# A change to a kernel

A Trainium2 kernel in Tile for eight cores. Each change is traced through the code before it is run; then its result is given, and at the end why.

## The inputs

From the reference program:

~~~python
D_MODEL = 1024
BATCH = 1
SEQ = 512
DEPTH = 2
DA_HEADS = 4
DA_QK_DIM = 64
DA_V_DIM = 2 * DA_QK_DIM
RET_HEADS = 4
RET_QK_DIM = 64
RET_V_DIM = 64
RET_CHUNK = 128
SC_WIDTH = 256
SC_GROUPS = 4
CONV_W = 3
D_FF = 2816
REL_BUCKETS = 32
REL_MAX_DIST = 128
ROPE_THETA = 10000.0
Q_BLOCK = 128
EPS = 1e-6
N_BRANCH = 3
DA_QK_W = DA_HEADS * 2 * DA_QK_DIM
DA_V_W = DA_HEADS * DA_V_DIM
RET_QK_W = RET_HEADS * RET_QK_DIM
RET_V_W = RET_HEADS * RET_V_DIM
IN_SPLITS = (DA_QK_W, DA_QK_W, DA_V_W,
             RET_QK_W, RET_QK_W, RET_V_W, RET_V_W,
             SC_WIDTH, SC_WIDTH, SC_WIDTH,
             N_BRANCH * D_MODEL)
IN_WIDTH = 2 * DA_QK_W + DA_V_W + 2 * RET_QK_W + 2 * RET_V_W + 3 * SC_WIDTH + N_BRANCH * D_MODEL
kernel_name = "hybrid_gated_diffattn_retention_shortconv"
_drawn_inputs = setup_float32
def setup_float32(seed: int = 0) -> dict:
    key = jax.random.key(0)
    ks = jax.random.split(key, 24)
    f32 = jnp.float32
    nrm = lambda k, shape, s: jax.random.normal(k, shape, f32) * s
    gain = lambda k, shape: 1.0 + 0.05 * jax.random.normal(k, shape, f32)
    return {
        "x": nrm(ks[0], (BATCH, SEQ, D_MODEL), 1.0),
        "rel_bias": nrm(ks[1], (REL_BUCKETS, DA_HEADS), 0.5),
        "norm_mix_g": gain(ks[2], (DEPTH, D_MODEL)),
        "w_in": nrm(ks[3], (DEPTH, D_MODEL, IN_WIDTH), D_MODEL ** -0.5),
        "b_gate": nrm(ks[4], (DEPTH, N_BRANCH * D_MODEL), 0.02),
        "da_q_norm_g": gain(ks[5], (DEPTH, DA_QK_DIM)),
        "da_k_norm_g": gain(ks[6], (DEPTH, DA_QK_DIM)),
        "da_lambda": nrm(ks[7], (DEPTH, 4, DA_QK_DIM), 0.1),
        "da_subln_g": gain(ks[8], (DEPTH, DA_V_DIM)),
        "ret_norm_g": gain(ks[9], (DEPTH, RET_V_DIM)),
        "sc_conv_w": nrm(ks[10], (DEPTH, CONV_W, SC_WIDTH), CONV_W ** -0.5),
        "sc_conv_b": nrm(ks[11], (DEPTH, SC_WIDTH), 0.02),
        "w_branch_da": nrm(ks[12], (DEPTH, DA_V_W, D_MODEL), DA_V_W ** -0.5),
        "w_branch_ret": nrm(ks[13], (DEPTH, RET_V_W, D_MODEL), RET_V_W ** -0.5),
        "w_branch_sc": nrm(ks[14], (DEPTH, SC_WIDTH, D_MODEL), SC_WIDTH ** -0.5),
        "w_out": nrm(ks[15], (DEPTH, D_MODEL, D_MODEL), 0.5 * D_MODEL ** -0.5),
        "norm_ffn_g": gain(ks[16], (DEPTH, D_MODEL)),
        "w_ffn_in": nrm(ks[17], (DEPTH, D_MODEL, 2 * D_FF), D_MODEL ** -0.5),
        "ffn_conv_w": nrm(ks[18], (DEPTH, CONV_W, D_FF), CONV_W ** -0.5),
        "ffn_conv_b": nrm(ks[19], (DEPTH, D_FF), 0.02),
        "w_ffn_out": nrm(ks[20], (DEPTH, D_FF, D_MODEL), 0.5 * D_FF ** -0.5),
    }
def setup_float32(seed=0):
    import zlib
    import numpy as np
    out = dict(_drawn_inputs(seed))
    spreads = {}
    factors = {'b_gate': 8.0,
     'da_q_norm_g': 3.538,
     'da_k_norm_g': 3.935,
     'da_subln_g': 3.94,
     'ret_norm_g': 4.405,
     'sc_conv_b': 7.136,
     'ffn_conv_b': 7.273}
    for name, (base, spread) in spreads.items():
        noise = np.random.default_rng([zlib.crc32(name.encode()), seed]).standard_normal(out[name].shape)
        drawn = base * np.exp(spread * noise) if base else spread * noise
        out[name] = __import__('jax').numpy.asarray(drawn.astype(out[name].dtype))
    for name, factor in factors.items():
        out[name] = (out[name] * factor).astype(out[name].dtype)
    return out
def setup_inputs():
    return {k: jnp.asarray(v).astype(jnp.bfloat16) for k, v in setup_float32(0).items()}
~~~

## The kernel

This version passes the check below. Parts that the changes do not touch are left out, as marked.

~~~python
import math
import numpy as np
import ml_dtypes
import concourse.bass as bass
from concourse import mybir
G8 = [list(range(8))]
AF = mybir.ActivationFunctionType
ALU = mybir.AluOpType
AX = mybir.AxisListType
BF = mybir.dt.bfloat16
F32 = mybir.dt.float32
HF = mybir.dt.float16
S, D, FF = 512, 1024, 2816
H = 2
TH = 4 // H
RW = 16 * TH
NG = 128 // RW
CW = D // NG
JB = CW // 128
NS = TH * 128
EW = 128 // NG
VW = 32 // NG
OW = EW + 2 * VW
EPS = 1e-6
PRIO = {
# ... lines 26 to 34 left out
    "rg": ((1.71, 8.1), (0.73, 5.62)),
    "sc": ((9.43, 4.09), (9.43, 4.09)),
    "ffn": ((10.46, 10.26), (10.46, 12.22)),
    "bulk": ((4.13, 7.38), (4.13, 6.83)),
    "gates": ((15.1, 8.74), (10.69, 8.74)),
}
FT = [(0, 128), (128, 128), (256, 96)]
def input_shard_spec():
    c8 = ("core_a", "core_b", "hbm")
    return {
        "rel_bias": (None, ("core_a", "core_b")),
        "sc_conv_w": (None, None, c8),
        "sc_conv_b": (None, c8),
        "ffn_conv_w": (None, None, c8),
        "ffn_conv_b": (None, c8),
        "w_ffn_out": (None, c8, None),
    }
def _bucket(n):
    nf = np.maximum(n, 1).astype(np.float32)
    large = 16 + (np.log(nf / np.float32(16)) / np.float32(math.log(8.0)) * np.float32(16)).astype(np.int32)
    return np.where(n < 16, n, np.minimum(large, 31))
# ... lines 56 to 81 left out
def kernel(tc, ins, outs):
    nc = tc.nc
    P, SP = nc.gpsimd, nc.sync
    class InOrder:
        def __init__(self, engine):
            self.engine, self.last = engine, None
        def __getattr__(self, name):
            f = getattr(self.engine, name)
            if name in ("dma_start", "partition_id"):
                return f
            def call(*args, **kw):
                inst = f(*args, **kw)
                if self.last is not None:
                    tc.add_manual_dep(inst.ins, self.last, mybir.DependencyInfo(mybir.DependencyClass.NoSync, mybir.DependencyReason.DATA), reason="issue order")
                self.last = inst.ins.name
                return inst
            return call
    V, A, T = InOrder(nc.vector), InOrder(nc.scalar), InOrder(nc.tensor)
    pid = SP.partition_id()
    tb = {k: nc.inline_tensor(v, name="tab_" + k) for k, v in _tables().items()}
    scratch = nc.dram_tensor("toep", [128, 640], BF)
    def coll(out, in_, kind, pat, stream, **sizes):
        with tc.collective(replica_groups=G8, shared_outs=[out], sems=1, stream=stream) as cc:
            (recv,) = cc.sems
            inc = cc.remote_dma_broadcast_einops(out, in_, remote_sem=recv, sizes=sizes or None, **{kind: pat})
            cc.wait_inc(recv, inc, acquire=[out])
    from contextlib import ExitStack
    with ExitStack() as es:
        cp = es.enter_context(tc.sbuf_pool(name="const", bufs=1))
# ... lines 111 to 118 left out
        xs = ap_.tile([64, D], BF, name="xs")
# ... lines 120 to 122 left out
        xr = [ap_.tile([128, CW], F32, name=f"xr{hf}") for hf in range(H)]
        idh = cp.tile([128, 128], HF, name="idh")
        A.dma_start(out=idh[:], in_=tb["idh"][:, :])
        vr = cp.tile([32, 128], BF, name="vr")
        A.dma_start(out=vr[0:16, :], in_=ins["norm_mix_g"].rearrange("l (k p) -> (l k) p", p=128))
        A.dma_start(out=vr[16:32, :], in_=ins["norm_ffn_g"].rearrange("l (k p) -> (l k) p", p=128))
        ones = cp.tile([1, 128], BF, name="ones")
        V.memset(ones[:], 1.0)
        mhalf = cp.tile([128, 8], F32, name="mhalf")
        V.memset(mhalf[:], -0.5)
        epsc = cp.tile([128, 1], F32, name="epsc")
        V.memset(epsc[:], EPS)
        warm = cp.tile([1, 1], F32, name="warm")
        A.preload_act_table_set("natural_log_exp_and_others")
        A.activation(warm[:], epsc[0:1, :], AF.Ln)
        idn = cp.tile([128, 128], BF, name="idn")
        V.tensor_copy(idn[:], idh[:])
        sel = cp.tile([128, 128], F32, name="sel")
        gcol = cp.tile([128, 32], F32, name="gcol")
        p_ = pt.tile([128, 512], BF, tag="tr", name="p_")
# ... lines 143 to 145 left out
        cs = cp.tile([128, 4, 128], HF, name="cs")
        dec = cp.tile([128, 512], BF, name="dec")
        qr = cp.tile([4, 64], BF, name="qr")
        scr = cp.tile([8, 32], BF, name="scr")
        fcr = cp.tile([8, 352], BF, name="fcr")
        lam_r = cp.tile([128, 2, 4, 64], BF, name="lam_r")
        bg = cp.tile([1, 2, 3, 128], BF, name="bg")
        gdaf = cp.tile([128, 2, 128], BF, name="gdaf")
        gref = cp.tile([128, 2, 64], BF, name="gref")
        rb = cp.tile([33, 1], BF, name="rb")
        oh = cp.tile([33, 640], BF, name="oh")
        rbb = cp.tile([33, 128], BF, name="rbb")
        tv = cp.tile([128, 640], BF, name="tv")
        Bt = cp.tile([128, 512], BF, name="Bt")
        qcol = cp.tile([64, 4], F32, name="qcol")
        qsc = cp.tile([128, 2], F32, name="qsc")
        sccol = cp.tile([32, 8], F32, name="sccol")
        fcol = cp.tile([128, 3, 8], F32, name="fcol")
        lp = cp.tile([128, 2, 2, 64], F32, name="lp")
        ls = cp.tile([128, 2, 2], F32, name="ls")
        nlam = cp.tile([128, 2], F32, name="nlam")
        gdas = cp.tile([128, 2, EW], F32, name="gdas")
        gres = cp.tile([128, 2, 2, VW], F32, name="gres")
        def consts_dma():
            V.memset(rb[32:33, :], -1e30)
            P.dma_start(out=rb[0:32, :], in_=ins["rel_bias"][:, :])
            P.dma_start(out=oh[:], in_=tb["oh"][:, :])
            P.dma_start(out=cs[:], in_=tb["cs"][:, :, :])
            P.dma_start(out=qr[0:2, :], in_=ins["da_q_norm_g"][:, :])
            P.dma_start(out=qr[2:4, :], in_=ins["da_k_norm_g"][:, :])
            P.dma_start(out=scr[0:6, :], in_=ins["sc_conv_w"].rearrange("l k c -> (l k) c"))
            P.dma_start(out=scr[6:8, :], in_=ins["sc_conv_b"][:, :])
        def consts_attn():
            V.tensor_copy(rbb[:], rb[:, 0:1].to_broadcast([33, 128]))
            pv = pb.tile([128, 2, 512], F32, tag="big", name="pv")
# ... lines 181 to 186 left out
            p_ = pt.tile([128, 512], BF, tag="tr", name="p_")
# ... lines 188 to 191 left out
            p_ = pt.tile([128, 512], BF, tag="tr", name="p_")
            T.transpose(p_[0:32, 0:8], scr[:], idn[0:8, 0:8])
            V.tensor_copy(sccol[:], p_[0:32, 0:8])
        def late_dma():
            SP.dma_start(out=fcr[0:6, :], in_=ins["ffn_conv_w"].rearrange("l k c -> (l k) c"))
            SP.dma_start(out=fcr[6:8, :], in_=ins["ffn_conv_b"][:, :])
            SP.dma_start(out=lam_r[:], in_=ins["da_lambda"].rearrange("l f d -> (l f d)").partition_broadcast(128).rearrange("p (l f d) -> p l f d", l=2, f=4))
            SP.dma_start(out=gdaf[:], in_=ins["da_subln_g"].rearrange("l d -> (l d)").partition_broadcast(128).rearrange("p (l d) -> p l d", l=2))
            SP.dma_start(out=gref[:], in_=ins["ret_norm_g"].rearrange("l d -> (l d)").partition_broadcast(128).rearrange("p (l d) -> p l d", l=2))
            SP.dma_start(out=sel[:], in_=tb["sel"][:, :])
        def consts_late():
            for i, (c0, cn) in enumerate(FT):
                yield "T", 0.1, {"acq": "tr"}
                p_ = pt.tile([128, 512], BF, tag="tr", name="p_")
# ... lines 206 to 222 left out
        gs = [ap_.tile([128, 2 + S], BF, name=f"gs{i}") for i in range(3)]
        for i in range(3):
            V.memset(gs[i][:, 0:2], 0.0)
        cx = ap_.tile([32, 2 + S], F32, name="cx")
        V.memset(cx[:, 0:2], 0.0)
        W = {}
        loads = []
        def load(out, in_, after=None):
            inst = SP.dma_start(out=out, in_=in_)
            if after:
                tc.add_manual_dep(inst.ins, after, mybir.DependencyInfo(mybir.DependencyClass.Sync, mybir.DependencyReason.DATA), reason="exchange first")
            depth = 3 if len(loads) > 23 else 7
            if len(loads) >= depth:
                tc.add_manual_dep(inst.ins, loads[-depth], mybir.DependencyInfo(mybir.DependencyClass.Sync, mybir.DependencyReason.DATA), reason="load depth")
            loads.append(inst.ins.name)
        def load_in(l, part, half=None):
            h = pid // 2
            if part == 0 and not half:
                W["in", l] = wp.tile([128, 8, 928], BF, tag="w_in", name="w_in")
# ... lines 242 to 257 left out
        def load_mid(l, part):
            if part == 0:
                wda = wp.tile([128, NG, D], BF, tag="w_da", name="w_da")
# ... lines 261 to 263 left out
                wre = wp.tile([8 * VW, NG, D], BF, tag="w_re", name="w_re")
# ... lines 265 to 267 left out
                wsc = wp.tile([128, 2, D], BF, tag="w_sc", name="w_sc")
                s = ins["w_branch_sc"][l].rearrange("(r w p) c -> r p w c", r=8, w=2)
                for r in range(8):
                    load(out=wsc[r * 16:(r + 1) * 16], in_=s[r])
                W["da", l], W["re", l], W["sc", l] = wda, wre, wsc
            else:
                wo = wp.tile([128, NG, JB, D], BF, tag="w_o", name="w_o")
# ... lines 275 to 280 left out
        def load_ffn(l):
            wf = wp.tile([128, 8, 704], BF, tag="w_f", name="w_f")
            src = ins["w_ffn_in"][l].rearrange("(k p) c -> p k c", p=128)
            for k in range(0, 8, 4):
                load(out=wf[:, k:k + 4, 0:352], in_=src[:, k:k + 4, bass.ds(pid * 352, 352)])
                load(out=wf[:, k:k + 4, 352:704], in_=src[:, k:k + 4, bass.ds(FF + pid * 352, 352)])
            w2 = wp.tile([128, 3, D], BF, tag="w_f2", name="w_f2")
            for i, (c0, cn) in enumerate(FT):
                load(out=w2[0:cn, i, :], in_=ins["w_ffn_out"][l, c0:c0 + cn, :])
            W["f", l], W["f2", l] = wf, w2
        HOP = {"T": 0.3, "V": 0.2, "A": 0.2, "P": 0.2}
        free = {"T": 0.0, "V": 0.0, "A": 0.0, "P": 0.0}
        slots = {"big": [0.0], "at": [0.0] * 3, "mx": [0.0], "tr": [0.0] * 2}
        done = {}
        tasks = []
        def prio(kind, l, hf):
            return PRIO[kind][l][hf]
        class Task:
            def __init__(self, key, gen, prio, at=0.0):
                self.key, self.gen, self.prio = key, gen, prio
                self.ready, self.engine = at, None
                self.ask = None
                self.step()
            def step(self):
                try:
                    self.ask = next(self.gen)
                except StopIteration:
                    self.ask = None
                    done[self.key] = self.ready
        def spawn(key, gen, prio, at=0.0):
            task = Task(key, gen, prio, at)
            if task.ask is not None:
                tasks.append(task)
            after(key) if task.ask is None else None
            return task
        clock = [0.0]
        TICK = 3.413
        columns = {}
        def pe_time(start, cost):
            now, left = start, cost / 0.5128
            while left > 1e-6:
                k = int(now / TICK)
                rate = 0.5128 if columns.get(k - 1, 0.0) >= 3.06 else 0.8333
                n = min(left, ((k + 1) * TICK - now) / rate + 1e-6)
                columns[k] = columns.get(k, 0.0) + n
                now += n * rate
                left -= n
            return now
        def drive():
            while tasks:
                best = None
                for n, task in enumerate(tasks):
                    ask = task.ask
                    if ask[0] == "W":
                        if any(k not in done for k in ask[1]):
                            continue
                        est = max([task.ready] + [done[k] + ask[2] for k in ask[1]])
                    else:
                        est = task.ready + (HOP[ask[0]] if ask[0] != task.engine else 0.0)
                        est = max(est, free[ask[0]])
                        if len(ask) > 2 and "acq" in ask[2]:
                            have = slots[ask[2]["acq"]]
                            if not have:
                                continue
                            est = max(est, min(have) + HOP["T"])
                    k = (est, task.prio, n)
                    if best is None or k < best[0]:
                        best = (k, task)
                (est, _, _), task = best
                ask = task.ask
                clock[0] = est
                if ask[0] == "W":
                    task.ready, task.engine = est, None
                    task.step()
                else:
                    opt = ask[2] if len(ask) > 2 else {}
                    if "acq" in opt:
                        have = slots[opt["acq"]]
                        have.remove(min(have))
                    end = pe_time(est, ask[1]) if ask[0] == "T" else est + ask[1]
                    free[ask[0]] = end
                    task.ready, task.engine = end, ask[0]
                    if "rel" in opt:
                        slots[opt["rel"]].append(end)
                    task.step()
                if task.ask is None:
                    tasks.remove(task)
                    after(task.key)
        hT = {}
        got = {}
        kv = {}
        frs = {}
        def gather(hf, hs, key):
            ht = ap_.tile([128, 8 * TH, 8, 16], HF, tag=f"hT{key}{hf}", name=f"hT{key}{hf}")
            with tc.collective(replica_groups=G8, shared_outs=[ht[:]], sems=2, stream=f"h{hf}") as cc:
                incs = []
                for recv, m in zip(cc.sems, (0, 4 * TH)):
                    incs.append(cc.remote_dma_broadcast_einops(ht[:, m:m + 4 * TH], hs[:, m:m + 4 * TH], remote_sem=recv, repeat="R p m a -> S p m R a"))
                for recv, inc, m in zip(cc.sems, incs, (0, 4 * TH)):
                    cc.wait_inc(recv, inc, acquire=[ht[:, m:m + 4 * TH]])
            return ht
        def first_norm():
            junk = wk.tile([64, 512], F32, tag="junk0", bufs=1, name="junk0")
            junk2 = wk.tile([64, 512], F32, tag="junk1", bufs=1, name="junk1")
            ss = sm.tile([128, 1], F32, tag="ss", name="ss")
            sv = sm.tile([128, 1], F32, tag="sv", name="sv")
            A.activation(junk[:, 0:512], xs[:, 0:512], AF.Square, scale=1.0 / 32, accum_out=ss[0:64])
            V.scalar_tensor_tensor(junk2[:], xs[:, 512:1024], 1.0 / D, xs[:, 512:1024], ALU.mult, ALU.mult, accum_out=sv[0:64])
            V.tensor_scalar(sv[0:64], sv[0:64], EPS, None, ALU.add)
            rs = sm.tile([128, 1], F32, tag="rs", name="rs")
            A.activation(rs[0:64], ss[0:64], AF.Ln, bias=sv[0:64])
            A.activation(rs[0:64], rs[0:64], AF.Exp, scale=-0.5)
            hb = wk.tile([64, D], HF, tag="hb0", bufs=1, name="hb0")
            A.preload_act_table_set("exp_and_others")
            V.tensor_scalar(hb[:], xs[:], rs[0:64], None, ALU.mult)
            tp = pt.tile([128, 512], HF, tag="tr", name="tp0")
            for j in range(8):
                T.transpose(tp[:, j * 64:(j + 1) * 64], hb[:, j * 128:(j + 1) * 128], idh[0:64, 0:64])
            for hf in range(H):
                if hf:
                    yield
                hs = wk.tile([128, 8, RW], HF, tag="hs", name="hs")
                V.tensor_tensor(
                    hs[:], tp[:].rearrange("p (k w) -> p k w", k=8)[:, :, hf * RW:(hf + 1) * RW],
                    gcol[:, 0:8].unsqueeze(2).to_broadcast([128, 8, RW]), ALU.mult,
                )
                hT["a", 0, hf] = gather(hf, hs[:].rearrange("p k (t a) -> p (k t) a", a=16), "a")
        def norm_and_gather(l, hf, gbase, key):
            x = xr[hf]
            yield "A", 0.4
            junk = wk.tile([128, CW], F32, tag="junk", name="junk")
            ss = sm.tile([128, 1], F32, tag="ss", name="ss")
            A.activation(junk[:], x[:], AF.Square, scale=1.0 / 32, accum_out=ss[:])
            yield "T", 0.25, {"acq": "tr"}
            pm = pt.tile([128, 512], F32, tag="tr", name="pm")
            T.matmul(pm[:, 0:1], lhsT=sel[:], rhs=ss[:], start=True, stop=True)
            yield "V", 0.07, {"rel": "tr"}
            ms = sm.tile([128, 1], F32, tag="ms", name="ms")
            V.tensor_scalar(ms[:], pm[:, 0:1], EPS, None, ALU.add)
            yield "P", 0.5
            rs = sm.tile([128, 1], F32, tag="rs", name="rs")
            P.tensor_tensor(rs[:], ms[:], mhalf[:, 0:1], ALU.pow)
            yield "V", 0.27
            hb = wk.tile([128, CW], HF, tag="hb", name="hb")
            V.tensor_scalar(hb[:], x[:], rs[:], None, ALU.mult)
            yield "T", 0.2, {"acq": "tr"}
            tp = pt.tile([128, 512], HF, tag="tr", name="tp")
            for j in range(JB):
                T.transpose(tp[:, j * 128:(j + 1) * 128], hb[:, j * 128:(j + 1) * 128], idh[:])
            yield "V", 0.34, {"rel": "tr"}
            hs = wk.tile([128, 8, RW], HF, tag="hs", name="hs")
            V.tensor_tensor(
                hs[:].rearrange("p (n j) w -> p j n w", n=NG),
                tp[:, 0:JB * 128].rearrange("p (j n w) -> p j n w", j=JB, n=NG),
                gcol[:, gbase:gbase + 8].rearrange("p (n j) -> p j n", n=NG).unsqueeze(3).to_broadcast([128, JB, NG, RW]),
                ALU.mult,
            )
            hT[key, l, hf] = gather(hf, hs[:].rearrange("p k (t a) -> p (k t) a", a=16), key)
        def h_rhs(ht, k):
            return ht[:, k * TH:(k + 1) * TH].rearrange("p t r a -> p (t r a)")
        def h_lhs(ht, k, t):
            return ht[:, k * TH + t].rearrange("p r a -> p (r a)")
        def bulk(l, hf):
            if l:
                yield "W", [("add", 0, hf)], 2.2
                yield "W", [("add", 0, hf), ("ffn", 0, 1)] + ([("bulk", 1, 0)] if hf else []), 0.0
            elif hf:
                yield "W", [("bulk", 0, 0)], 0.0
            w = W["in", l]
            ht = hT["a", l, hf]
            split = (l, hf) == (0, 1)
            tags = ("mx", "at") if split else ("big", None)
            prs = []
            order = [(t, k) for t in range(TH) for k in range(8)]
            if (l, hf) == (0, 0):
                order.sort(key=lambda tk: tk[1] // 4)
            if 1:
                for t, k in order:
                    if k % 2 == 0:
                        yield "T", 0.46, ({"acq": tags[t]} if k == 0 and tags[t] else {})
                    if (t, k) == (0, 0):
                        if hf == 0:
                            kv["k", l] = ap_.tile([128, S], HF, tag="kT", name="kT")
                            kv["v", l] = ap_.tile([128, 4, 160], BF, tag="vall", name="vall")
                        osd = wk.tile([128, NG, TH, OW], BF, tag="osd", name="osd")
                        got["osd", l, hf] = osd
                        if not split:
                            pr = pb.tile([128, 2, 512], F32, tag="big", name="pr")
                            prs = [(pr[:], 0, "big")]
                    if split and k == 0:
                        pr = (pa if t else px_).tile([128, 1, 512], F32, tag=tags[t], name="pr1")
                        prs.append((pr[:], t, tags[t]))
                    T.matmul(pr[:, 0 if split else t, 0:448], lhsT=h_lhs(ht, k, t), rhs=w[:, k, 0:448], start=k == 0, stop=k == 7)
            spawn(("qk", l, hf), qk_part(l, hf, prs, osd), prio("qk", l, hf), free["T"])
            yield "T", 1.05, {"acq": "at"}
            psc = pa.tile([128, 512], F32, tag="at", name="psc")
            for k in range(8):
                T.matmul(psc[0:96, 0:NS], lhsT=w[:, k, 448:544], rhs=h_rhs(ht, k), start=k == 0, stop=k == 7)
            spawn(("sc", l, hf), sc_part(l, hf, psc), prio("sc", l, hf), free["T"])
        def gates(l, hf):
            yield "W", [("bulk", l, hf)] + ([("gates", l, 0)] if hf else []), 0.0
            if (l, hf) == (0, 0):
                yield "W", [("gate weights",)], 0.0
            w = W["in", l]
            ht = hT["a", l, hf]
            osg = wk.tile([128, NG, TH, 3 * EW], BF, tag="osg", name="osg")
            for t in range(TH):
                for k in range(8):
                    if k % 2 == 0:
                        yield "T", 0.6 if k == 0 else 0.4, ({"acq": "at"} if k == 0 else {})
                    if k == 0:
                        pg = pa.tile([128, 512], F32, tag="at", name="pg")
                        T.matmul(pg[:, 0:384], lhsT=ones[:], rhs=bg[0:1, l].rearrange("p b c -> p (b c)"), start=True, stop=False)
                    T.matmul(pg[:, 0:384], lhsT=h_lhs(ht, k, t), rhs=w[:, k, 544:928], start=False, stop=k == 7)
                spawn(("gate", l, hf, t), gate_part(l, hf, osg, pg, t), prio("gate", l, hf), free["T"])
        def gate_part(l, hf, osg, pg, t):
            yield "A", 0.4, {"rel": "at"}
            A.activation(
                osg[:, :, t, :].rearrange("p n (b c) -> p n b c", b=3),
                pg[:, 0:384].rearrange("p (b n c) -> p n b c", b=3, n=NG), AF.Tanh, scale=0.5,
            )
            if t == TH - 1:
                yield "W", [("gate", l, hf, 0)], 0.0
                org = ap_.tile([128, 8, 3 * EW], BF, tag=f"org{hf}", name=f"org{hf}")
                coll(org[:], osg[:].rearrange("p n t c -> p (n t) c"), "rearrange", "R (S a) m c -> S (m a) R c", f"g{hf}", a=16)
                got["org", l, hf] = org
        def qk_part(l, hf, prs, osd):
            vall = kv["v", l]
            parts = [(pr[:, :, 0:256].rearrange("p t (x c) -> p t x c", x=2), pr, slice(t0, t0 + TH // len(prs))) for pr, t0, _ in prs]
            k_ = len(prs)
            d = lambda full: full / k_ + 0.1 * (k_ > 1)
            sq = wk.tile([128, TH, 2, 64], F32, tag="sq", name="sq")
            for qk, pr, ts in parts:
                yield "A", d(0.27)
                A.activation(sq[:, ts], qk[:, :, :, 0:64], AF.Square, scale=0.125)
            yield "V", 0.4
            ss = sm.tile([128, TH * 2], F32, tag="qss", name="qss")
            V.reduce_sum(ss[:].rearrange("p (t x) -> p t x", x=2), sq[:], axis=AX.X)
            V.tensor_scalar(ss[:], ss[:], EPS, None, ALU.add)
            yield "P", 0.0
            rs = sm.tile([128, TH * 2], F32, tag="qrs", name="qrs")
            P.tensor_tensor(rs[:], ss[:], mhalf[:, 0:TH * 2], ALU.pow)
            rt = wk.tile([128, TH, 32], F32, tag="rt", name="rt")
            for qk, pr, ts in parts:
                yield "A", d(0.32)
                A.copy(vall[:, hf * TH + ts.start:hf * TH + ts.stop, :], pr[:, :, 256:416])
                yield "A", d(0.1)
                A.activation(rt[:, ts], pr[:, :, 416:448], AF.Tanh, scale=0.5)
            qkb = wk.tile([128, TH, 2, 128], HF, tag="qkb", name="qkb")
            ct = cs[:, hf * TH:(hf + 1) * TH, :]
            ra = wk.tile([128, TH, 2, 64], F32, tag="ra", name="ra")
            rb_ = wk.tile([128, TH, 2, 64], F32, tag="rb_", name="rb_")
            for qk, pr, ts in parts:
                n = ts.stop - ts.start
                yield "V", d(0.34)
                V.tensor_tensor(ra[:, ts], qk[:, :, :, 64:128], ct[:, ts, 0:64].unsqueeze(2).to_broadcast([128, n, 2, 64]), ALU.mult)
                yield "V", d(0.4)
                V.tensor_tensor(rb_[:, ts, :, 0:32], qk[:, :, :, 96:128], ct[:, ts, 64:96].unsqueeze(2).to_broadcast([128, n, 2, 32]), ALU.mult)
                V.tensor_tensor(rb_[:, ts, :, 32:64], qk[:, :, :, 64:96], ct[:, ts, 96:128].unsqueeze(2).to_broadcast([128, n, 2, 32]), ALU.mult)
            for qk, pr, ts in parts:
                n = ts.stop - ts.start
                yield "V", d(0.34)
                V.tensor_tensor(
                    qkb[:, ts, :, 0:64], qk[:, :, :, 0:64],
                    rs[:].rearrange("p (t x) -> p t x", x=2)[:, ts].unsqueeze(3).to_broadcast([128, n, 2, 64]), ALU.mult,
                )
            yield "V", 0.34
            V.tensor_tensor(qkb[:, :, :, 64:128], ra[:], rb_[:], ALU.add)
            got["qkb", l, hf] = qkb
            spawn(("rg", l, hf), rg_part(osd, rt, prs), prio("rg", l, hf), free["V"])
        def rg_part(osd, rt, prs):
            for pr, t0, tag in prs:
                yield "V", 0.2 / len(prs), {"rel": tag}
                for t in range(TH // len(prs)):
                    V.scalar_tensor_tensor(
                        osd[:, :, t0 + t, EW + VW:EW + 2 * VW], rt[:, t0 + t, :].rearrange("p (n e) -> p n e", n=NG), 1.0,
                        pr[:, t, 416:448].rearrange("p (n e) -> p n e", n=NG), ALU.add, ALU.mult,
                    )
        def sc_part(l, hf, psc):
            scr3 = [wk.tile([32, NS], F32, tag=f"sc{n}", name=f"sc{n}") for n in range(3)]
            for n in (1, 2, 0):
                yield "A", 0.27, ({} if n else {"rel": "at"})
                A.copy(scr3[n][:], psc[n * 32:(n + 1) * 32, 0:NS])
            yield "V", 0.34
            o0 = hf * NS
            V.tensor_tensor(cx[:, 2 + o0:2 + o0 + NS], scr3[2][:], scr3[1][:], ALU.mult)
            yield "A", 0.27
            sy = wk.tile([32, NS], F32, tag="sy", name="sy")
            wc = lambda k: sccol[:, l * 3 + k:l * 3 + k + 1]
            A.activation(sy[:], cx[:, 2 + o0:2 + o0 + NS], AF.Identity, bias=sccol[:, 6 + l:7 + l], scale=wc(2))
            yield "V", 0.4
            V.scalar_tensor_tensor(sy[:], cx[:, 1 + o0:1 + o0 + NS], wc(1), sy[:], ALU.mult, ALU.add)
            yield "V", 0.4
            V.scalar_tensor_tensor(sy[:], cx[:, o0:o0 + NS], wc(0), sy[:], ALU.mult, ALU.add)
            yield "V", 0.4
            scs = wk.tile([32, 8, RW], BF, tag="scs", name="scs")
            for t in range(TH):
                V.tensor_tensor(
                    scs[:, :, t * 16:(t + 1) * 16],
                    scr3[0][:, t * 128:(t + 1) * 128].rearrange("p (s a) -> p s a", a=16),
                    sy[:, t * 128:(t + 1) * 128].rearrange("p (s a) -> p s a", a=16), ALU.mult,
                )
            scT = ap_.tile([128, 2, RW], BF, tag=f"scT{hf}", name=f"scT{hf}")
            coll(scT[:], scs[:], "rearrange", "R (w p) S c -> S (R p) w c", f"s{hf}", w=2)
            got["scT", l, hf] = scT
        def att(l, hf):
            yield "W", [("qk", l, hf)] + ([("kT", l, 0)] if hf else []), 0.0
            osd, qkb = got["osd", l, hf], got["qkb", l, hf]
            kT, vall = kv["k", l], kv["v", l]
            yield "T", 0.27, {"acq": "tr"}
            tq = pt.tile([128, 512], HF, tag="tr", name="tq")
            for x in range(2):
                for t in range(TH):
                    T.transpose(tq[:, x * NS + t * 128:x * NS + (t + 1) * 128], qkb[:, t, x, :], idh[:])
            yield "V", 0.26
            qT = wk.tile([128, NS], HF, tag="qT", name="qT")
            V.tensor_scalar(qT[:], tq[:, 0:NS], qsc[:, l:l + 1], None, ALU.mult)
            yield "A", 0.26, {"rel": "tr"}
            A.copy(kT[:, hf * NS:(hf + 1) * NS], tq[:, NS:2 * NS])
            done["kT", l, hf] = free["A"]
            rl = sm.tile([128, TH], F32, tag="rl", name="rl")
            po = {}
            for t in range(TH):
                spawn(("soft", l, hf, t), soft(l, hf, t, qT, kT, vall, rl, osd), prio("soft", l, hf), max(free["V"], free["A"]))
            rT = wk.tile([128, 4, NS], BF, tag="rT", name="rT")
            for j in range((hf + 1) * TH):
                t0 = max(0, j - hf * TH)
                n = NS - t0 * 128
                f0 = (hf * TH + t0 - j) * 128
                yield "T", n * 0.00052, {"acq": "at"}
                ps = pa.tile([128, 512], F32, tag="at", name="psr")
                T.matmul(ps[:, 0:n], lhsT=kT[64:128, j * 128:(j + 1) * 128], rhs=qT[64:128, t0 * 128:NS], start=True, stop=True)
                yield "V", 0.34 if n > 128 else 0.2, {"rel": "at"}
                V.tensor_tensor(rT[:, j, t0 * 128:NS], ps[:, 0:n], dec[:, f0:f0 + n], ALU.mult)
            yield "T", 0.1 + 0.1 * hf, {"acq": "at"}
            po = pa.tile([128, TH, 32], F32, tag="at", name="por")
            for t in range(TH):
                i = hf * TH + t
                for j in range(i + 1):
                    T.matmul(po[:, t, :], lhsT=rT[:, j, t * 128:(t + 1) * 128], rhs=vall[:, j, 128:160], start=j == 0, stop=j == i)
            yield "A", 0.15, {"rel": "at"}
            for t in range(TH):
                A.copy(osd[:, :, t, EW:EW + VW], po[:, t, :].rearrange("p (n e) -> p n e", n=NG))
            yield "W", [("soft", l, hf, 0), ("soft", l, hf, 1), ("rg", l, hf)], 0.0
            orx = ap_.tile([128, 8, OW], BF, tag=f"orx{hf}", name=f"orx{hf}")
            coll(orx[:], osd[:].rearrange("p n t c -> p (n t) c"), "rearrange", "R (S a) m c -> S (m a) R c", f"o{hf}", a=16)
            got["orx", l, hf] = orx
        def soft(l, hf, t, qT, kT, vall, rl, osd):
            i = hf * TH + t
            nk = (i + 1) * 128
            yield "T", 0.13 * (i + 1), {"acq": "at"}
            ps = pa.tile([128, 512], F32, tag="at", name="ps")
            T.matmul(ps[:, 0:nk], lhsT=idn[:], rhs=Bt[:, 512 - nk:512], start=True, stop=False)
            T.matmul(ps[:, 0:nk], lhsT=qT[0:64, t * 128:(t + 1) * 128], rhs=kT[0:64, 0:nk], start=False, stop=True)
            yield "V", 0.1 + 0.12 * (i + 1)
            nm = sm.tile([128, 1], F32, tag="nm", bufs=6, name="nm")
            V.tensor_reduce(nm[:], ps[:, 0:nk], axis=AX.X, op=ALU.max, negate=True)
            yield "A", 0.3 + 0.09 * (i + 1), {"rel": "at"}
            pe = wk.tile([128, 512], HF, tag="pe", bufs=4, name="pe")
            A.activation(pe[:, 0:nk], ps[:, 0:nk], AF.Exp, bias=nm[:], accum_out=rl[:, t:t + 1])
            yield "T", 0.07 * (i + 1), {"acq": "tr"}
            tp = pt.tile([128, 512], HF, tag="tr", name="tpe")
            for j in range(i + 1):
                T.transpose(tp[:, j * 128:(j + 1) * 128], pe[:, j * 128:(j + 1) * 128], idh[:])
            e = "V" if t == 0 else "A"
            yield e, 0.08 + 0.09 * (i + 1), {"rel": "tr"}
            pT = wk.tile([128, 512], HF, tag="pT", bufs=4, name="pT")
            if t == 0:
                V.tensor_copy(pT[:, 0:nk], tp[:, 0:nk])
            else:
                A.copy(pT[:, 0:nk], tp[:, 0:nk])
            yield "V", 0.06
            V.reciprocal(rl[:, t:t + 1], rl[:, t:t + 1])
            yield "T", 0.07 * (i + 1), {"acq": "at"}
            po = pa.tile([128, 128], F32, tag="at", name="po")
            for j in range(i + 1):
                T.matmul(po[:], lhsT=pT[:, j * 128:(j + 1) * 128], rhs=vall[:, j, 0:128], start=j == 0, stop=j == i)
            yield "V", 0.14, {"rel": "at"}
            V.tensor_scalar(osd[:, :, t, 0:EW], po[:].rearrange("p (n e) -> p n e", n=NG), rl[:, t:t + 1], None, ALU.mult)
        def mix(l, hf):
            yield "W", [("att", l, hf)], 1.8
            yield "W", [("late",)], 0.0
            orx = got["orx", l, hf]
            yield "A", 0.16
            o5 = orx[:].rearrange("p (h m) c -> p h m c", m=2)
            sr = wk.tile([128, 8, VW], F32, tag="osr", name="osr")
            A.activation(sr[:], orx[:, :, EW:EW + VW], AF.Square, scale=0.125)
            yield "V", 0.27
            a = wk.tile([128, 4, EW], F32, tag="oa", name="oa")
            V.scalar_tensor_tensor(a[:], o5[:, :, 1, 0:EW], nlam[:, l:l + 1], o5[:, :, 0, 0:EW], ALU.mult, ALU.add)
            yield "A", 0.2
            sq = wk.tile([128, 4, EW], F32, tag="osq", name="osq")
            ss = sm.tile([128, 8], F32, tag="oss", name="oss")
# ... lines 674 to 678 left out
            pm = pt.tile([128, 512], F32, tag="tr", name="pm2")
            T.matmul(pm[:, 0:8], lhsT=sel[:], rhs=ss[:], start=True, stop=True)
            yield "V", 0.07, {"rel": "tr"}
            ms = sm.tile([128, 8], F32, tag="oms", name="oms")
            V.tensor_scalar(ms[:], pm[:, 0:8], EPS, None, ALU.add)
            yield "P", 0.0
            rs = sm.tile([128, 8], F32, tag="ors", name="ors")
            P.tensor_tensor(rs[:], ms[:], mhalf[:], ALU.pow)
            powered = free["P"] + 1.65
            yield "V", 0.5
            V.tensor_tensor(a[:], a[:], gdas[:, l, :].unsqueeze(1).to_broadcast([128, 4, EW]), ALU.mult)
            rg = wk.tile([128, 4, 2 * VW], F32, tag="org", name="org")
# ... lines 691 to 694 left out
            V.tensor_tensor(rg[:].rearrange("p h (m c) -> p (h m) c", m=2), rg[:].rearrange("p h (m c) -> p (h m) c", m=2), orx[:, :, EW + VW:EW + 2 * VW], ALU.mult)
            done["pow", l, hf] = powered
            yield "W", [("pow", l, hf)], 0.0
            yield "W", [("sc", l, hf), ("gate", l, hf, 1)], 2.3
            yield "V", 0.34
            an = wk.tile([128, 4, EW], HF, tag="oan", name="oan")
            V.tensor_tensor(an[:], a[:], rs[:, 0:4].unsqueeze(2).to_broadcast([128, 4, EW]), ALU.mult)
            rn = wk.tile([128, 4, 2 * VW], HF, tag="orn", name="orn")
            V.tensor_tensor(rn[:], rg[:], rs[:, 4:8].unsqueeze(2).to_broadcast([128, 4, 2 * VW]), ALU.mult)
            yield "T", 0.2, {"acq": "tr"}
            tp = pt.tile([128, 512], HF, tag="tr", name="tpo")
            T.transpose(tp[:, 0:128], an[:].rearrange("p h e -> p (h e)"), idh[:])
            T.transpose(tp[0:8 * VW, 128:256], rn[:].rearrange("p h e -> p (h e)"), idh[:])
            def wsel(w, k, n):
                return w[:, k, :].rearrange("p (r n c) -> p n r c", n=NG, c=EW)[:, n]
            yield "V", 0.14
            oT = wk.tile([128, 2, 128], HF, tag="oT", name="oT")
            V.tensor_copy(oT[:, 0, :], tp[:, 0:128])
            A.copy(oT[0:8 * VW, 1, :], tp[0:8 * VW, 128:256])
            slots["tr"].append(free["V"])
            free["A"] = max(free["A"], free["V"]) + 0.1
            yield "T", 0.4, {"acq": "tr"}
            scT = got["scT", l, hf]
            z2 = pt.tile([128, 512], F32, tag="tr", name="z2")
            for k in range(2):
                for n in range(NG):
                    T.matmul(z2[n * RW:(n + 1) * RW, 0:CW], lhsT=scT[:, k, :], rhs=wsel(W["sc", l], k, n), start=k == 0, stop=k == 1)
            gt = got["org", l, hf][:].rearrange("p r (b c) -> p r b c", b=3)
            y = [wk.tile([128, CW], HF, tag=f"y{b}", name=f"y{b}") for b in range(3)]
# ... lines 724 to 728 left out
            zz = px_.tile([128, 2, 256], F32, tag="mx", name="zz")
# ... lines 730 to 744 left out
            tp = pt.tile([128, 512], F32, tag="tr", name="tpy")
# ... lines 746 to 749 left out
            yT = wk.tile([128, JB, 128], BF, tag="yT", name="yT")
            V.tensor_copy(yT[:].rearrange("p j w -> p (j w)"), tp[:, 0:JB * 128])
            yield "T", 1.2, {"acq": "mx"}
            px = px_.tile([128, 512], F32, tag="mx", name="px")
# ... lines 754 to 761 left out
            V.scalar_tensor_tensor(xr[hf][:], px[:, 0:CW], 0.5, xr[hf][:], ALU.mult, ALU.add)
            yield from norm_and_gather(l, hf, 16 + l * 8, "b")
        def ffn(l, hf):
            yield "W", [("mix", l, hf)], 2.2
            yield "W", [("gates", l, 1)] + ([("ffn", l, 0)] if hf else []), 0.0
            wf, w2 = W["f", l], W["f2", l]
            ht = hT["b", l, hf]
            aT = wk.tile([128, 3, NS], BF, tag="aT", name="aT")
            for i, (c0, cn) in enumerate(FT):
                gu = []
                for x, base in ((0, 0), (1, 352)):
                    for k in range(8):
                        if k % 4 == 0:
                            yield "T", 0.53, ({"acq": "at"} if k == 0 else {})
                        if k == 0:
                            pu = pa.tile([128, 512], F32, tag="at", name=f"gu{x}")
                            gu.append(pu)
                        T.matmul(pu[0:cn, 0:NS], lhsT=wf[:, k, base + c0:base + c0 + cn], rhs=h_rhs(ht, k), start=k == 0, stop=k == 7)
                    if x == 0:
                        box = {}
                        spawn(("conv", l, hf, i), conv(l, hf, i, gu[0], box), prio("conv", l, hf), free["T"])
                spawn(("act", l, hf, i), swish(l, hf, i, gu[1], box, aT), prio("act", l, hf), free["T"])
            yield "W", [("act", l, hf, 1)], 0.0
            fs = wk.tile([128, NG, TH, CW], BF, tag="fs", name="fs")
            pfs = []
            def out_mm(t, x, i):
                c0, cn = FT[i]
                T.matmul(pfs[t * 2 + x], lhsT=aT[0:cn, i, t * 128:(t + 1) * 128], rhs=w2[0:cn, i, x * 512:(x + 1) * 512], start=i == 0, stop=i == 2)
            for t in range(TH):
                for x in range(2):
                    yield "T", 0.53, {"acq": "at" if t else "big"} if (t or not x) else {}
                    if t == 0 and x == 0:
                        pf = pb.tile([128, 2, 512], F32, tag="big", name="pf")
                        pf0 = pf[:]
                    if t == 1:
                        pf = pa.tile([128, 512], F32, tag="at", name="pfx")
                    pfs.append(pf[:] if t else pf[:, x, :])
                    out_mm(t, x, 0)
                    out_mm(t, x, 1)
            yield "W", [("act", l, hf, 2)], 0.0
            for t in range(TH):
                for x in range(2):
                    yield "T", 0.27
                    out_mm(t, x, 2)
                    if t:
                        spawn(("pf", l, hf, x), evac(fs, pfs[2 + x], x), prio("pf", l, hf), free["T"])
                    elif x:
                        spawn(("pf", l, hf, 2), evac(fs, pf0, 2), prio("pf", l, hf), free["T"])
            yield "W", [("pf", l, hf, x) for x in range(3)], 0.0
            fr = ap_.tile([128, 8, CW], BF, tag=f"fr{hf}", name=f"fr{hf}")
            coll(fr[:], fs[:].rearrange("p n t c -> p (n t) c"), "rearrange", "R (S a) m c -> S (m a) R c", f"f{hf}", a=16)
            frs[hf] = fr
        def evac(fs, pf, x):
            h2 = NG // 2
            if x == 2:
                yield "V", 1.13, {"rel": "big"}
                V.tensor_copy(fs[:, :, 0, :], pf.rearrange("p x (n c) -> p (x n) c", n=h2))
            else:
                yield "A", 0.5, {"rel": "at"}
                A.copy(fs[:, x * h2:(x + 1) * h2, 1, :], pf.rearrange("p (n c) -> p n c", n=h2))
        def conv(l, hf, i, gu, box):
            cn = FT[i][1]
            o0 = hf * NS
            g = gs[i]
            fc = lambda k: fcol[0:cn, i, l * 3 + k:l * 3 + k + 1]
            yield "A", 0.27
            A.copy(g[0:cn, 2 + o0:2 + o0 + NS], gu[0:cn, 0:NS])
            yield "A", 0.4, {"rel": "at"}
            cv = wk.tile([128, NS], F32, tag="cv", name="cv")
            box["cv"] = cv
            A.activation(cv[0:cn, :], gu[0:cn, 0:NS], AF.Identity, bias=fcol[0:cn, i, 6 + l:7 + l], scale=fc(2))
            yield "V", 0.34
            V.scalar_tensor_tensor(cv[0:cn, :], g[0:cn, 1 + o0:1 + o0 + NS], fc(1), cv[0:cn, :], ALU.mult, ALU.add)
            yield "V", 0.34
            V.scalar_tensor_tensor(cv[0:cn, :], g[0:cn, o0:o0 + NS], fc(0), cv[0:cn, :], ALU.mult, ALU.add)
            yield "A", 0.3
            th = wk.tile([128, NS], F32, tag="th", name="th")
            A.activation(th[0:cn, :], cv[0:cn, :], AF.Tanh)
            yield "V", 0.34
            V.scalar_tensor_tensor(th[0:cn, :], th[0:cn, :], 1.0, cv[0:cn, :], ALU.add, ALU.mult)
            box["th"] = th
        def swish(l, hf, i, gu, box, aT):
            cn = FT[i][1]
            yield "W", [("conv", l, hf, i)], 0.0
            yield "V", 0.34, {"rel": "at"}
            V.tensor_tensor(aT[0:cn, i, :], gu[0:cn, 0:NS], box["th"][0:cn, :], ALU.mult)
        def ffn_add(l, hf):
            yield "W", [("ffn", l, hf)], 3.3
            fr = frs[hf]
            yield "T", 1.05, {"acq": "mx"}
            px = px_.tile([128, 512], F32, tag="mx", name="pxf")
            for r in range(8):
                T.matmul(px[:, 0:CW], lhsT=idn[:], rhs=fr[:, r, :], start=r == 0, stop=r == 7)
            yield "V", 0.34, {"rel": "mx"}
            if l == 0:
                V.tensor_tensor(xr[hf][:], px[:, 0:CW], xr[hf][:], ALU.add)
                yield from norm_and_gather(1, hf, 8, "a")
            else:
                final(hf, px)
        o7 = outs[0][0].rearrange("(t p) (n c) -> t p n c", t=4, n=NG)
        def final(hf, px):
            xo = wk.tile([128, CW], BF, tag="xo", name="xo")
            V.tensor_tensor(xo[:], px[:, 0:CW], xr[hf][:], ALU.add)
            fin = ap_.tile([128, 8, CW], BF, tag=f"fr{hf}", name=f"fin{hf}")
            h2 = NG // 2
            with tc.collective(replica_groups=G8, shared_outs=[fin[:]], sems=2, stream=f"f{hf}") as cc:
                incs = []
                for x, recv in enumerate(cc.sems):
                    incs.append(cc.remote_dma_broadcast_einops(
                        fin[:, x * h2 * TH:(x + 1) * h2 * TH], xo[x * 64:(x + 1) * 64], remote_sem=recv, sizes=dict(a=16), repeat="R (m a) c -> S (R a) m c"))
                for x, (recv, inc) in enumerate(zip(cc.sems, incs)):
                    cc.wait_inc(recv, inc, acquire=[fin[:, x * h2 * TH:(x + 1) * h2 * TH]])
            for x in range(2):
                for t in range(TH):
                    (A if t else SP).dma_start(
                        out=o7[hf * TH + t, :, x * h2:(x + 1) * h2],
                        in_=fin[:, x * h2 * TH:(x + 1) * h2 * TH].rearrange("p (n t) c -> t p n c", t=TH)[t],
                    )
        def load_rows():
            for hf in range(H):
                px = px_.tile([128, 512], F32, tag="mx", name="px0")
                for n in range(NG):
                    T.matmul(px[n * RW:(n + 1) * RW, 0:CW], lhsT=idn[0:64, hf * RW:(hf + 1) * RW], rhs=xs[:, n * CW:(n + 1) * CW], start=True, stop=True)
                V.tensor_copy(xr[hf][:], px[:, 0:CW])
        def after(key):
            if key == ("bulk", 0, 0):
                load_mid(0, 0)
                load_mid(0, 1)
                load_ffn(0)
                spawn(("late",), consts_late(), 3.5, 14.0)
            elif key == ("gates", 0, 1):
                load_in(1, 0)
                load_in(1, 1)
            elif key == ("mix", 0, 1):
                load_mid(1, 0)
                load_mid(1, 1)
            elif key == ("ffn", 0, 1):
                load_ffn(1)
        consts_dma()
        load_in(0, 0, 0)
        norm = first_norm()
        next(norm)
        load_in(0, 0, 4)
        SP.dma_start(out=bg[0:1], in_=ins["b_gate"].rearrange("l (b s c) -> s l b c", b=3, s=8)[bass.ds(pid, 1)])
        load_in(0, 1)
        SP.dma_start(out=dec[:], in_=tb["dec"][bass.ds(pid // 2, 1)])
        consts_attn()
        load_rows()
        next(norm, None)
        late_dma()
        for l in range(2):
            for hf in range(H):
                spawn(("bulk", l, hf), bulk(l, hf), prio("bulk", l, hf))
                spawn(("gates", l, hf), gates(l, hf), prio("gates", l, hf))
                spawn(("att", l, hf), att(l, hf), prio("att", l, hf))
                spawn(("mix", l, hf), mix(l, hf), prio("mix", l, hf))
                spawn(("ffn", l, hf), ffn(l, hf), prio("ffn", l, hf))
                spawn(("add", l, hf), ffn_add(l, hf), prio("add", l, hf))
        done["gate weights",] = 11.0
        drive()
~~~

## The check

Each version is built for the chip and then run in the instruction-level simulator with its race detector on. The run must end, and the outputs must be finite and agree with the reference within bounds. A version can fail by a data race, a semaphore race, a deadlock, NaN or inf, wrong values, a read of memory that it has not written, or a refusal by the build. The simulator fills memory that was never written with NaN and refuses most reads of bytes that still belong to an earlier tile. Tile gives a tile its slot at its first write; tiles of one tag take their slots in the order in which the code first writes them, while other ready work may be reordered; a deadlock over slots is found when the kernel is built.

## Change 1, to the kernel above

~~~diff
--- before.py
+++ after.py
@@ -472,6 +472,14 @@
                         prs.append((pr[:], t, tags[t]))
                     T.matmul(pr[:, 0 if split else t, 0:448], lhsT=h_lhs(ht, k, t), rhs=w[:, k, 0:448], start=k == 0, stop=k == 7)
             spawn(("qk", l, hf), qk_part(l, hf, prs, osd), prio("qk", l, hf), free["T"])
+            if (l, hf) == (0, 0):
+                spawn(("psc", 0, 0), psc_part(l, hf), prio("sc", l, hf), free["T"])
+            else:
+                yield from psc_part(l, hf)
+        def psc_part(l, hf):
+            w, ht = W["in", l], hT["a", l, hf]
+            if (l, hf) == (0, 0):
+                yield "W", [("psc weights",)], 0.0
             yield "T", 1.05, {"acq": "at"}
             psc = pa.tile([128, 512], F32, tag="at", name="psc")
             for k in range(8):
@@ -918,4 +926,5 @@
                 spawn(("ffn", l, hf), ffn(l, hf), prio("ffn", l, hf))
                 spawn(("add", l, hf), ffn_add(l, hf), prio("add", l, hf))
         done["gate weights",] = 11.0
+        done["psc weights",] = 7.0
         drive()
~~~

### Trace

1. Hunks.
 - Hunk 1, for (0,0) only, moves the `psc` acquisition, its eight matmuls and the `sc` spawn from `bulk` into a task `("psc",0,0)`. The other three halves use `yield from`. It touches tag "at", `w[:, k, 448:544]`, `ht`, and through `sc_part` the buffer `cx`.
 - Hunk 2 adds `done["psc weights",] = 7.0`.

2. Names and shapes. `psc_part` rebinds `w` and `ht` to the tiles `bulk` used, and the matmul operands are unchanged. `("sc",0,0)` is still spawned and `mix` waits for it. `done["psc weights",]` is set before `drive()`, so the "W" can be met. These close.

3. `bulk(0,0)` now ends before `psc`. Its eight T requests of 0.46 start at 0.3. They need 8 × 0.46/0.5128 = 7.18 columns. Tick 0 gives 3.113/0.8333 = 3.74 at the cold rate, and the other 3.44 take 1.76 warm, so the end is about 5.18. `done["bulk",0,0]` becomes 5.18, and the loads in `after` are issued before the psc matmuls. Those loads use other tags than `w_in`, so the psc weights are not replaced.

4. Which half's `psc` is written first? `bulk(0,1)` waits only on `("bulk",0,0)`, so its T request has est 5.18 + 0.3 = 5.48 and tag "mx" is free. The psc task's "W" gives 7.0, and its T request cannot be earlier than 7.3. `bulk(0,1)` steps at 5.48, 5.94, 6.40 and 6.86, leaving `free["T"]` near 7.32. From there both have est equal to `free["T"]`, because the continuing task pays no hop. The tie falls to priority: bulk(0,1) has 7.38 and psc has `prio("sc",0,0)` = 9.43, so bulk wins. It wins each later tie too, including its own `yield "T", 1.05, {"acq": "at"}`, where both face the same slot list. The half-1 psc is therefore emitted first, at about 9.2 to 10.2, and the half-0 one follows no earlier than that.

5. Does order between the halves matter? In `sc_part`, half 0 writes `cx[:, 2:258]` and half 1 writes `cx[:, 258:514]`. Half 1 then reads `cx[:, 1 + o0:...]` from column 257 and `cx[:, o0:...]` from column 256. Columns 256 and 257 belong to half 0. The only other printed write is `V.memset(cx[:, 0:2], 0.0)`. No "W" in `sc_part` names `("sc", l, 0)`. Before the change, `bulk(0,1)` could not start until half 0's psc was written.

6. Can half 0 still write `cx` before half 1 reads it? Half 1's `sc` task starts about 1.05 ahead with priority 4.09. Uncontended: copies 10.4 to 11.2, `cx` write 11.4 to 11.75, `sy` 11.95 to 12.2, first carried read near 12.4. Half 0's psc ends near 11.26, its copies run about 11.45 to 12.3, and its `cx` write lands near 12.5. With half 1 winning the A tie at `sy`, half 0's third copy slips to about 12.53 and its write's request for V to 12.73. Half 1 reads first by a few tenths. The margin is thin. `qk(0,1)` also uses A from about 10.8, and its priority is in the omitted PRIO lines; if it beats `sc`, half 0 could write first.

7. If half 1 reads first, Tile records the later half-0 write as following the read, since dependences come from access history and V is held in emission order by `InOrder`. It is not a race. The `scalar_tensor_tensor` over column 257 takes bytes never written, NaN in the simulator. The NaN passes into `sy`, `scs`, `scT`, then `z2` and the residual rows.

8. Slots. The half-0 psc may take an "at" slot after the split bulk tile and the half-1 psc, which is three tiles. `sc_part` frees psc tiles through A copies that do not depend on the later matmul, and `rg_part` frees the split tile. No cycle appears. PSUM groups begin with `start=k == 0` in their own tiles, so no bank is shared. The two `s0` and `s1` collectives are on separate streams, and their emission order is the same on each core.

9. Forecast: the order of the psc matmuls is reversed for certain by the priorities. Half 1 then probably reads columns 256 and 257 of `cx` before half 0 writes them, and the first thing seen would be NaN from never-written memory. The residual chance of a pass is that A contention lets half 0 catch up in the model's schedule.

Verdict before the run: it produces NaN or inf (chance of passing: 25 in 100).

### Result

The version read memory that it had not written, or went out of bounds.

~~~text
concourse.bass_interp.WorkerFailure: Worker process crashed during simulation: 1 (exit code 1), 2 (exit code 1), 3 (exit code 1), 4 (exit code 1), 5 (exit code 1), 6 (exit code 1), 7 (exit code 1), 8 (exit code 1)
Worker 1 raised RuntimeError: Attempt to read data for sbuf tensor cx_180 (id: 44) accessed memory that's partially uninitialized
(The other workers' errors are in this exception's `raised`, and on stderr.)
~~~

## Trying a fix

Steps 4 to 7 found this: `cx_180`, partially uninitialized on workers 1 to 8, is `cx`, whose columns 256 and 257 half 1 reads too early. Half 1's `sc_part` must wait for `("sc", l, 0)`; at its top, half 0's `psc` stays late and temporaries never overlap.

~~~diff
--- before.py
+++ after.py
@@ -566,4 +566,6 @@
                     )
         def sc_part(l, hf, psc):
+            if hf:
+                yield "W", [("sc", l, 0)], 0.0
             scr3 = [wk.tile([32, NS], F32, tag=f"sc{n}", name=f"sc{n}") for n in range(3)]
             for n in (1, 2, 0):
~~~

Half 0's `cx` write is now emitted before half 1 touches `cx`, so the carried columns are written. The new risk is that half 1's `psc` keeps one of three "at" slots while half 0's `psc` needs another. The other holders release theirs without needing either `sc` task, so the wait can be met. Emission order of other tasks may shift and expose a further unguarded order, which is the smaller risk. Chance of passing: 86 in 100.

The patched version passed the check.

The pass confirms that emitting half 0's `sc` task before half 1's removes the refused read; the patched version was not run on a chip. The patch cures the fault but adds more order than needed: only the carry reads must follow half 0's `cx` write. Half 1's copies and its own `cx` write now also wait for the whole `("sc", l, 0)`, giving up that overlap and holding an "at" slot longer. Whether the wait could move down to just before the carry reads also depends on how many slots `wk` gives the tags `sc0` to `sc2`, which is in left-out lines: with one slot each, half 1 would hold a tile that half 0 needs.

## Why change 1 failed

Tile orders accesses in the order in which the code emits them, so a read emitted before its producer's write gets no dependence on it. In the passing kernel, half 0's psc was emitted before `("bulk", 0, 0)` was done. That head start protected the carry, not a wait. A chip would be harmed: half 1's convolution takes whatever bytes lie there, so its first two positions come out wrong.

The trace in hindsight. The cause was right, but the predicted first symptom was not. Steps 4 to 6 decided it: recounted, `bulk(0,1)` starts at 5.48, reaches 7.32 after four slices and 9.16 after eight, so half 1's psc ends near 10.21. Half 1 first reads the carry near 12.47 and half 0 asks for V for its write near 12.74. These counts leave out `att(0,0)`, which asks for T near 8.99, and `qk(0,1)`, which asks for A again near 10.83; the priorities of both are in left-out lines.

Step 9 is false in "the first thing seen would be NaN from never-written memory": the simulator refused the partially uninitialized read of `cx` itself. Step 7's account of NaN passing into `sy`, `scs` and `scT` was therefore never reached.

Step 6 rested on the unprinted `qk` priority. The result settles that doubt: half 0 did not catch up in time.

To carry over. When a producer task is delayed in a kernel whose emission order comes from a modelled scheduler, check, for every buffer that carries data from that task to another, that the code itself puts the write before the read, for example by a wait; a head start that came from an unrelated `done` key disappears with the delay.
